# A change to a kernel

A Trainium2 kernel in raw Bass for eight cores. Each change is traced through the code before it is run; then its result is given, and at the end why.

## The inputs

From the reference program:

~~~python
D_MODEL = 1024
BATCH = 1
SEQ = 2048
DEPTH = 1
MEM_LEN = 256
EXPAND = 2
D_MIX = EXPAND * D_MODEL
D_CONV = 3 * D_MIX // 8
D_GMLP = 3 * D_MIX // 8
D_XATT = D_MIX - D_CONV - D_GMLP
N_XHEADS = 4
XHEAD_DIM = D_XATT // N_XHEADS
CONV_WIDTH = 31
N_CONV_GROUPS = D_CONV // 128
CHUNK = 128
GMLP_HEAD = 128
N_GMLP_HEADS = D_GMLP // GMLP_HEAD
ALPHA = (2.0 * DEPTH) ** 0.25
BETA = (8.0 * DEPTH) ** -0.25
LN_EPS = 1e-5
D_IN_PROJ = 3 * D_CONV + 3 * D_GMLP + 2 * D_XATT
kernel_name = "hybrid_conv_gmlp_memxattn_deepnorm"
_drawn_inputs = setup_inputs
def setup_inputs(seed: int = 0) -> dict:
    key = jax.random.key(seed)
    ks = jax.random.split(key, 20)
    f32 = jnp.float32
    L = DEPTH
    nrm = lambda k, shp: jax.random.normal(k, shp, f32)
    return {
        "x": nrm(ks[0], (BATCH, SEQ, D_MODEL)),
        "mem": nrm(ks[1], (BATCH, MEM_LEN, D_MODEL)),
        "w_in": nrm(ks[2], (L, D_MODEL, D_IN_PROJ)) * D_MODEL ** -0.5,
        "b_in": 0.02 * nrm(ks[3], (L, D_IN_PROJ)),
        "conv_w": nrm(ks[4], (L, CONV_WIDTH, D_CONV)) * CONV_WIDTH ** -0.5,
        "conv_b": 0.02 * nrm(ks[5], (L, D_CONV)),
        "conv_ln_g": 1.0 + 0.05 * nrm(ks[6], (L, D_CONV)),
        "conv_ln_b": 0.02 * nrm(ks[7], (L, D_CONV)),
        "gmlp_ln_g": 1.0 + 0.05 * nrm(ks[8], (L, D_GMLP)),
        "gmlp_ln_b": 0.02 * nrm(ks[9], (L, D_GMLP)),
        "gmlp_ws": nrm(ks[10], (L, N_GMLP_HEADS, CHUNK, CHUNK)) * CHUNK ** -0.5,
        "gmlp_bs": 1.0 + 0.05 * nrm(ks[11], (L, N_GMLP_HEADS, CHUNK)),
        "w_kv": nrm(ks[12], (L, D_MODEL, 2 * D_XATT)) * D_MODEL ** -0.5,
        "b_kv": 0.02 * nrm(ks[13], (L, 2 * D_XATT)),
        "w_out": nrm(ks[14], (L, D_MIX, D_MODEL)) * (D_MIX ** -0.5) * BETA,
        "b_out": 0.02 * nrm(ks[15], (L, D_MODEL)),
        "ln_g": 1.0 + 0.05 * nrm(ks[16], (L, D_MODEL)),
        "ln_b": 0.02 * nrm(ks[17], (L, D_MODEL)),
    }
def setup_inputs(seed=0):
    import zlib
    import numpy as np
    out = dict(_drawn_inputs(seed))
    spreads = {}
    factors = {'mem': 3.901,
     'b_in': 8.0,
     'conv_b': 8.0,
     'conv_ln_g': 22.166,
     'conv_ln_b': 59.451,
     'gmlp_ln_g': 37.279,
     'gmlp_ln_b': 198.394,
     'gmlp_bs': 25.392,
     'w_kv': 3.712,
     'b_kv': 49.342,
     'b_out': 18.961,
     'ln_b': 2.881}
    for name, (base, spread) in spreads.items():
        noise = np.random.default_rng([zlib.crc32(name.encode()), seed]).standard_normal(out[name].shape)
        drawn = base * np.exp(spread * noise) if base else spread * noise
        out[name] = __import__('jax').numpy.asarray(drawn.astype(out[name].dtype))
    for name, factor in factors.items():
        out[name] = (out[name] * factor).astype(out[name].dtype)
    return out
~~~

## The kernel

This version passes the check below. Parts that the changes do not touch are left out, as marked.

~~~python
from contextlib import ExitStack
import numpy as np
import concourse.bass as bass
from concourse import mybir
P = 128
CORES = 8
HALO = 32
F32 = mybir.dt.float32
F32R = mybir.dt.float32r
ACT = mybir.ActivationFunctionType
ALU = mybir.AluOpType
AX = mybir.AxisListType
def panel_order(n_out):
    order = []
    for p in range(3):
        order += [("glu", p), ("a", p)]
    order += [("k", 0), ("k", 1), ("q", 0), ("q", 1), ("x_gate", 0), ("x_gate", 1), ("mem_v", 0), ("mem_v", 1)]
    for kind in ("v", "u", "gmlp_gate", "conv_gate"):
        order += [(kind, p) for p in range(3)]
    return order + [("out", n) for n in range(n_out)]
FIRST = {"a": 0, "glu": 6, "conv_gate": 12, "u": 18, "v": 24, "gmlp_gate": 30, "q": 36, "x_gate": 40}
FIRST_KV = {"k": 0, "mem_v": 4}
Y_FIRST = [12, 14, 6, 8, 10, 0, 2, 4]
def layer(nc, x, x_rows, mem, weights, columns, ws, bias_rows, out_rows, out):
    KD, XW = x.shape[1:]
    OWN, D = x_rows.shape
    MEM = mem.shape[2]
    NH = ws.shape[1]
    DC = NH * P
    NG = DC // P
    DX = bias_rows.shape[1] - 2 * DC
    NX = DX // P
    T = OWN // P
    MC = MEM // P
    HALF = 512
    LAST, _, PW = weights.shape
    PC = PW // KD
    N_OUT = (2 * DC + DX) // PC
    IN = LAST - N_OUT
    NC_IN = (6 * DC + 2 * DX) // P
    KV = 2 * NX
    NV = NC_IN + KV + 5 * NG
    TAPS = (columns.shape[1] - NV - 1) // NG
    ALPHA = 2.0 ** 0.25
    EPS = 1e-5
    SCALE = float(P) ** -0.5
    C2 = DC // 2
    KH = KD // 2
    assert NG == 6 and NH == 6 and NX == 4 and KD == 8 and T == 2 and MC == 2 and D == 2 * HALF
    assert TAPS - 1 <= HALO and XW == HALO + OWN and OWN == PC and MEM == PC and PW == 2 * D
    panels = panel_order(N_OUT)
    assert len(panels) == LAST
    first, y_first = FIRST, Y_FIRST
    GATES = 3
    WARM = 18
    LATE = 3
    side = {9: [("row_sum", 0)], 10: [("score", 0)], 11: [("score", 1)], 14: [("p_turn", 0)], 15: [("p_turn", 1)],
            16: [("attend", 0)], 17: [("attend", 1)], 21: [("mix", 0)], 22: [("mix", 1)], 23: [("mix", 2)],
            IN: [("c_turn", 0), ("c_turn", 1)], IN + 1: [("c_spread", 0)]}
    PAIR_USES = [s for j in sorted(side) for s in side[j]]
    use_of = {k: u for u, k in enumerate(PAIR_USES)}
    tap_ops = iter([(g, k) for g in range(NG) for k in range(TAPS + 1)])
    TAP_COUNTS = [9, 9, 9, 9, 9, 10, 10, 10, 9, 8, 9, 13, 12, 10, 9, 9, 11, 9, 8, 4, 4, 2]
    assert sum(TAP_COUNTS) == NG * (TAPS + 1)
    tap_plan = {2 + i: [next(tap_ops) for _ in range(n)] for i, n in enumerate(TAP_COUNTS)}
    WR = 3
    PIECES = {0: (1, 1, 2, 2, 1, 1), 1: (2, 2, 2, 2), 2: (4, 4)}
    XQ = len(PIECES[0])
    pieces_of = lambda j: len(PIECES[j]) if j in PIECES else 1
    pieces_to = lambda j: sum(pieces_of(i) for i in range(j + 1))
    k_piece = lambda j, n: slice(sum(PIECES[j][:n]), sum(PIECES[j][:n + 1]))
    def piece(j, n, part="all"):
        k = k_piece(j, n) if j in PIECES else slice(0, KD)
        at, width = k.start * PC, (k.stop - k.start) * PC
        cut = at + (3 * width // 8 if j < 5 or j == LAST - 1 else 7 * width // 8 if j < IN else 6 * width // 8)
        return {"all": slice(at, at + width), "gpsimd": slice(at, cut), "vector": slice(cut, at + width)}[part]
    OUT_PARTS = [(t, slice(half * HALF, (half + 1) * HALF)) for t in range(T) for half in range(2)]
    APART = OUT_PARTS[1]
    QUARTER = HALF // 2
    LAST_QUARTERS = [slice(HALF + q * QUARTER, HALF + (q + 1) * QUARTER) for q in range(2)]
    ctx = ExitStack()
    with ctx:
        def sb(name, shape, dt=F32, where=ctx):
            return where.enter_context(nc.sbuf_tensor(name, shape, dt))
        def sem(name):
            return ctx.enter_context(nc.semaphore(name))
        PS = ctx.enter_context(nc.psum_tensor("banks", [P, 8, HALF], F32))
# ... lines 88 to 101 left out
        ident = sb("ident", [P, P])
# ... lines 103 to 108 left out
        N_LN = 3 * T
        bn = sb("bn", [P, N_LN, 4, 6])
        mv = sb("mean_var", [P, N_LN, 2])
        ve = sb("var_eps", [P, N_LN])
        rstd = sb("rstd", [P, N_LN])
# ... lines 114 to 121 left out
        ws_low = sb("ws_lower", [P, NH, P], F32, early)
        early.close()
        yp = sb("y_split", [P, N_OUT, 2, 2 * OWN], F32R)
        early = ExitStack()
        kt = sb("k_split", [P, 2, NX, MEM], F32R, early)
        early.close()
        mixed = sb("mix_scaled", [P, 2, 2, T, P])
        gated = sb("gate_tmp", [P, GATES, 2, OWN])
        early = ExitStack()
        x_hi = sb("x_hi", [P, KD, XW], F32R, early)
        x_lo = sb("x_lo", [P, KD, XW], F32R, early)
        early.close()
        out_bc = sb("out_rows", [P, 3, D])
# ... lines 135 to 142 left out
        vec_col = lambda k, c: cols[:, NC_IN + KV + k * NG + c:NC_IN + KV + k * NG + c + 1]
        CONV_B, CONV_G, CONV_BETA, GMLP_G, GMLP_BETA = range(5)
# ... lines 145 to 148 left out
        PAIR = 2 * 2 * MC * OWN
        p_part = lambda part, p: qpv[:, p * PAIR + part * PAIR // 2:p * PAIR + (part + 1) * PAIR // 2].rearrange(
            "p (h c s) -> p h c s", h=2, c=MC)
        q_part = lambda part, hd: qpv[:, PAIR + (hd * 2 + part) * OWN:PAIR + (hd * 2 + part + 1) * OWN]
        v_part = lambda part, t: qpv[:, (part * T + t) * DC:(part * T + t + 1) * DC]
        y_part = lambda part, n: yp[:, n, part, :].rearrange("p (c s) -> p c s", c=2)
        y_pair = lambda n: y[:, y_first[n]:y_first[n] + 2, :]
        c_norm = h[:, :, 0:OWN]
        def pair_of(kind, i):
            p = use_of[(kind, i)] % 2
            return PS[:, 2 * p:2 * p + 2, :]
        def bank_of(j, c=0):
            if j < 6:
                return PS[:, 4 + (2 * j + c) % 3, 0:XW]
            return PS[:, 4 + (j - 6) % 3, :].rearrange("p (c s) -> p c s", c=2)
        out_bank = lambda t, half: PS[:, ((6, 4), (5, 7))[t][half], :]
        quarter_bank = lambda q: out_bank(0, q)[:, 0:QUARTER]
        acc = [PS[:, 7, k * OWN:(k + 1) * OWN] for k in range(2)]
        mix_sums = lambda p: pair_of("mix", p).rearrange("p a (t n s) -> p a t n s", t=T, n=2)
        x_landed = [sem(f"x{n}_landed") for n in range(XQ)]
        mem_landed, rows_landed = sem("memory_landed"), sem("residual_landed")
        w_landed = [sem(f"w_landed{s}") for s in range(WR)]
        piece_landed = {(j, n): sem(f"panel{j}_piece{n}_landed") for j in PIECES for n in range(pieces_of(j))}
        cols_landed, ws_landed = sem("columns_landed"), sem("ws_landed")
        bias_landed, out_rows_landed = sem("bias_rows_landed"), sem("out_rows_landed")
        stored = sem("out_stored")
# ... lines 175 to 187 left out
        vm_added, vm_hi, vm_split = sem("memory_v_biased"), sem("memory_v_hi"), sem("memory_v_split")
        v_added, v_ready = sem("v_biased"), sem("v_ready")
        ln_stats, ln_mean, ln_var, ln_rstd = sem("ln_stats"), sem("ln_mean_var"), sem("ln_var_eps"), sem("ln_rstd")
        v_normed, vn_hi = sem("v_normed"), sem("v_norm_hi")
        vn_split = [sem("v_norm_split_by_gpsimd"), sem("v_norm_split_by_vector")]
        u_ready, gg_ready, gate_ready = sem("u_ready"), sem("gmlp_gate_ready"), sem("conv_gate_ready")
        mix_done, mix_scaled, mix_gated = sem("mixed"), sem("mix_scaled"), sem("mix_times_u")
        scored, max_ready, nmax_ready = sem("scored"), sem("score_max_ready"), sem("neg_max_ready")
        exp_done, inv_ready = sem("exp_done"), sem("inv_sums_ready")
        p_ready = sem("probs_ready")
        p_turned, p_hi, p_split = sem("probs_turned"), sem("probs_hi"), sem("probs_split")
        pv_done, attended = sem("pv_done"), sem("attended")
        c_turned, c_widened, c_spread = sem("conv_turned"), sem("conv_moments_wide"), sem("conv_moments_spread")
        c_centred, c_normed, c_act = sem("conv_centred"), sem("conv_normed"), sem("conv_activated")
        gate_used = sem("gate_tmp_used")
        y_hi_ready, y_split = sem("y_hi_ready"), sem("y_split_ready")
# ... lines 204 to 206 left out
        LN_V, LN_C, LN_O = 0, T, 2 * T
        STATS_V, STATS_C = 3 * T, 3 * T + 2 * T
        def landed(j, n):
            if j in PIECES:
                return piece_landed[j, n], 16
            return w_landed[j % WR], 16 * sum(i not in PIECES for i in range(j % WR, j + 1, WR))
        def bank_released(j):
            kind, p = panels[j]
            return {"glu": (sig_ready, 2 * (p + 1)), "a": (h_raw, 2 * (p + 1)), "k": (k_split, 2 * (p + 1)),
                    "q": (q_split, 2 * (p + 1)), "x_gate": (x_gate_ready, 2 * (p + 1)), "mem_v": (vm_added, p + 1),
                    "v": (v_added, p + 1), "u": (u_ready, 2 * (p + 1)), "gmlp_gate": (gg_ready, 2 * (p + 1)),
                    "conv_gate": (gate_ready, 2 * (p + 1))}[kind]
        def chunk_released(n):
            kind, p = panels[n // 2]
            return (sig_ready if kind == "glu" else h_raw), 2 * p + n % 2 + 1
        def pair_released(u):
            kind, i = PAIR_USES[u]
            return {"row_sum": (bias_ready, NH), "score": (exp_done, i + 1), "p_turn": (p_split, i + 1),
                    "attend": (attended, i + 1), "mix": (mix_scaled, 4 * (i + 1)),
                    "c_turn": (ln_stats, STATS_V + 2 * (i + 1)), "c_spread": (c_normed, 1)}[kind]
        def y_final(n):
            return (attended, n + 1) if n < 2 else (gate_used, n - 1)
        block = ctx.enter_context(nc.Block())
        @block.sync
        def _(sp):
            def load_piece(j, n):
                e = piece(j, n)
                sp.dma_start(wstage[:, j % WR, e], weights[j][:, e]).then_inc(landed(j, n)[0], 16)
            def load_w(j):
                if j >= WR:
                    sp.wait_ge(w_lo_pool, pieces_to(j - WR))
                    sp.wait_ge(w_lo_dve, pieces_to(j - WR))
                for n in range(pieces_of(j)):
                    load_piece(j, n)
# ... lines 241 to 263 left out
            for n, (t, e) in enumerate(OUT_PARTS):
                if (t, e) == APART:
                    sp.wait_ge(apart_done, 1)
                else:
                    sp.wait_ge(ln_done, sum(part != APART for part in OUT_PARTS[:n + 1]))
                sp.dma_start(out[t * P:(t + 1) * P, e], rows[:, t, e]).then_inc(stored, 16)
            sp.wait_ge(stored, len(OUT_PARTS) * 16)
        @block.tensor
        def _(pe):
            def product(dst, terms):
                for n, (w, v) in enumerate(terms):
                    m = pe.matmul(dst, w, v, start=(n == 0), stop=(n == len(terms) - 1))
                return m
            def three(w, v, steps):
                return [(w(a, k), v(b, k)) for k in range(steps) for a, b in ((0, 0), (0, 1), (1, 0))]
# ... lines 279 to 329 left out
            def side_stage(kind, i):
# ... lines 331 to 366 left out
                elif kind == "mix":
                    for split in vn_split:
                        pe.wait_ge(split, 1)
                    for c in range(2):
                        hd = 2 * i + c
                        for t in range(T):
                            m = product(mix_sums(i)[:, c, t, :, :],
                                        [(v_part(a, t)[:, hd * P:(hd + 1) * P], wst[:, :, hd, :]) for a in range(2)])
                    m.then_inc(mix_done, 1)
                elif kind == "c_turn":
                    pe.wait_ge(conv_summed, NG)
                    for c in range(NG):
                        m = pe.transpose(dst[:, c // 3, c % 3 * P:(c % 3 + 1) * P],
                                         c_norm[:, c, i * P:(i + 1) * P], ident[:])
                    m.then_inc(c_turned, 1)
                elif kind == "c_spread":
                    pe.wait_ge(c_widened, 2)
                    for n in range(2):
                        for t in range(T):
                            m = pe.transpose(dst[:, 0, (n * T + t) * P:(n * T + t + 1) * P], mixed[:, 0, n, t, :], ident[:])
                    m.then_inc(c_spread, 1)
            def project_out(n, t, e, d, first_n=0, last_n=N_OUT - 1):
                s = (IN + n) % WR
                panel = whl[:, s, :, :].rearrange("p h (c n) -> p h c n", c=2)
                for c in range(2):
                    yh, yl = (y_part(a, n)[:, c, t * P:(t + 1) * P] for a in range(2))
                    wh, wl = (panel[:, b, c, e] for b in range(2))
                    pe.matmul(d, yh, wh, start=(n == first_n and c == 0), stop=False)
                    pe.matmul(d, yh, wl, start=False, stop=False)
                    m = pe.matmul(d, yl, wh, start=False, stop=(n == last_n and c == 1))
                return m
            def project_half(n, t, half):
                last_n = N_OUT - LATE - 1 if (t, half) == (T - 1, 1) else N_OUT - 1
                return project_out(n, t, slice(half * HALF, (half + 1) * HALF), out_bank(t, half), last_n=last_n)
            def out_operands(n):
                pe.wait_ge(w_lo_pool, pieces_to(IN + n))
                pe.wait_ge(w_lo_dve, pieces_to(IN + n))
                pe.wait_ge(y_split, n + 1)
            pe.wait_ge(const_ready, 1)
            for n in range(WARM):
# ... lines 407 to 437 left out
        def _(act):
            def hi_piece(j, n):
                e = piece(j, n)
                act.wait_ge(*landed(j, n))
                act.copy(whl[:, j % WR, 0, e], wstage[:, j % WR, e]).then_inc(w_hi, 1)
            def weight_hi(j):
                if j >= WR:
                    act.wait_ge(panel_done, j - WR + 1)
                for n in range(pieces_of(j)):
                    hi_piece(j, n)
            def evacuate(j):
# ... lines 449 to 456 left out
                for c in range(2):
# ... lines 458 to 467 left out
                    if kind == "k":
                        act.activation(kt[:, 0, 2 * p + c, :], src, ACT.Identity, bias=bias).then_inc(k_hi, 1)
                    elif kind == "q":
                        act.activation(q_part(0, 2 * p + c), src, ACT.Identity, bias=bias).then_inc(q_hi, 1)
                    elif kind == "x_gate":
                        act.activation(y[:, 12 + 2 * p + c, :], src, ACT.Silu, bias=bias).then_inc(x_gate_ready, 1)
                    elif kind == "u":
                        act.activation(y[:, 6 + 2 * p + c, :], src, ACT.Gelu_apprx_tanh, bias=bias).then_inc(u_ready, 1)
                    elif kind == "gmlp_gate":
                        act.activation(gated[:, p, c, :], src, ACT.Silu, bias=bias).then_inc(gg_ready, 1)
                    else:
                        act.activation(y[:, 2 * p + c, :], src, ACT.Silu, bias=bias).then_inc(gate_ready, 1)
            def x_hi_piece(n):
                k = k_piece(0, n)
                act.wait_ge(x_landed[n], 16)
                act.copy(x_hi[:, k, :], x_stage[:, k, :]).then_inc(x_hi_ready, 1)
            def exponentials(i):
                act.wait_ge(nmax_ready, i + 1)
                for c in range(2):
                    for t in range(T):
                        hd = 2 * i + c
                        m = act.activation(probs[:, i, c * T + t, :], pair_of("score", i)[:, c, t * MEM:(t + 1) * MEM],
                                           ACT.Exp, bias=nmx[:, hd, t:t + 1], scale=SCALE, accum_out=sums[:, hd, t:t + 1])
                m.then_inc(exp_done, 1)
            def normalise_probs(i):
                act.wait_ge(inv_ready, i + 1)
                for n in range(2 * T):
                    hd, t = 2 * i + n // T, n % T
                    m = act.activation(probs[:, i, n, :], probs[:, i, n, :], ACT.Identity, scale=inv[:, hd, t:t + 1])
                m.then_inc(p_ready, 1)
            def memory_v_hi(p):
                act.wait_ge(vm_added, p + 1)
                act.copy(vm[:, 0, :, p * PC:(p + 1) * PC], vm_full(p)).then_inc(vm_hi, 1)
            def probs_hi(i):
                act.wait_ge(p_turned, i + 1)
                act.copy(p_part(0, i), pair_of("p_turn", i).rearrange("p h (c s) -> p h c s", c=MC)).then_inc(p_hi, 1)
            def v_norm_hi(t):
                act.wait_ge(v_normed, t + 1)
                act.wait_ge(pv_done, 2)
                act.copy(v_part(0, t), v_act[:, t, :]).then_inc(vn_hi, 1)
            def y_hi(n):
                act.wait_ge(*y_final(n))
                act.copy(y_part(0, n), y_pair(n)).then_inc(y_hi_ready, 1)
            def conv_silu(p):
                act.wait_ge(c_normed, 1)
                act.wait_ge(gate_used, p + 1)
                for c in range(2):
                    g = 2 * p + c
                    act.activation(gated[:, p, c, :], c_norm[:, g, :], ACT.Silu, bias=vec_col(CONV_BETA, g),
                                   scale=vec_col(CONV_G, g)).then_inc(c_act, 1)
            act.wait_ge(const_ready, 1)
            act.activation(primed[:], ones[:, 0:1].bitcast(F32), ACT.Sigmoid)
            for n in range(XQ):
                x_hi_piece(n)
                hi_piece(0, n)
# ... lines 523 to 527 left out
            for j in range(IN):
# ... lines 529 to 537 left out
                if j == 2:
                    act.wait_ge(mem_landed, 16)
                    for k in (slice(0, KH), slice(KH, KD)):
                        act.copy(mem_parts[:, 0, k, :], mem_stage[:, k, :]).then_inc(mem_hi, 1)
                elif j == 6:
                    act.wait_ge(msk, 1)
                    act.copy(wst[:, 0, :, :], ws_low[:]).then_inc(ws_hi, 1)
                elif j == 11:
                    exponentials(0)
# ... lines 547 to 553 left out
                    y_hi(0)
                elif j == 18:
                    y_hi(1)
                elif j == 19:
                    for t in range(T):
                        v_norm_hi(t)
                elif j in (24, 25):
                    y_hi(j - 22)
            y_hi(4)
            weight_hi(IN + WR)
            weight_hi(IN + WR + 1)
            conv_silu(0)
            conv_silu(1)
            y_hi(5)
# ... lines 568 to 576 left out
            act.activation(rows[:, t, e], rows[:, t, e], ACT.Identity,
                           scale=rstd[:, LN_O + t:LN_O + t + 1]).then_inc(apart_scaled, 1)
        @block.gpsimd
        def _(pool):
            def weight_lo(j):
                for n in range(pieces_of(j)):
                    e = piece(j, n, "gpsimd")
                    pool.wait_ge(w_hi, pieces_to(j - 1) + n + 1)
                    pool.tensor_tensor(whl[:, j % WR, 1, e], wstage[:, j % WR, e], whl[:, j % WR, 0, e].bitcast(F32),
                                       ALU.subtract).then_inc(w_lo_pool, 1)
            def inv_std(count, n, width):
                pool.wait_ge(ln_var, count)
                pool.tensor_tensor(rstd[:, n:n + width], ve[:, n:n + width], neg_half[:, 0:width], ALU.pow).then_inc(ln_rstd, 1)
            pool.memset(ident[:], 0.0).then_inc(idr, 1)
            pool.memset(neg_half[:], -0.5)
            pool.wait_ge(idr, 1)
            pool.affine_select(out=ident[:], in_=ident[:], compare_op=ALU.not_equal, fill=1.0, base=0,
                               pattern=[[-1, P]], channel_multiplier=1).then_inc(idr, 1)
            for j in range(WR):
                weight_lo(j)
            for j in range(IN):
                if j == 3:
                    pool.wait_ge(mem_hi, 1)
                    pool.tensor_tensor(mem_parts[:, 1, 0:KH, :], mem_stage[:, 0:KH, :], mem_parts[:, 0, 0:KH, :].bitcast(F32),
                                       ALU.subtract).then_inc(mem_split[0], 1)
                weight_lo(j + WR)
                if j == 5:
                    pool.wait_ge(ws_landed, 16)
                    pool.affine_select(out=ws_low[:], in_=ws_nat[:], compare_op=ALU.is_ge, fill=0.0, base=0,
                                       pattern=[[0, NH], [1, P]], channel_multiplier=-1).then_inc(msk, 1)
                elif j == 7:
                    pool.wait_ge(ws_hi, 1)
                    pool.tensor_tensor(wst[:, 1, :, :], ws_low[:], wst[:, 0, :, :].bitcast(F32), ALU.subtract).then_inc(ws_split, 1)
                elif j in (12, 13):
                    p = j - 12
                    pool.wait_ge(vm_hi, p + 1)
                    e = slice(p * PC, (p + 1) * PC)
                    pool.tensor_tensor(vm[:, 1, :, e], vm_full(p), vm[:, 0, :, e].bitcast(F32),
                                       ALU.subtract).then_inc(vm_split, 1)
                elif j == 18:
                    inv_std(1, LN_V, T)
                elif j == 19:
                    pool.wait_ge(vn_hi, 1)
                    pool.tensor_tensor(v_part(1, 0), v_act[:, 0, :], v_part(0, 0).bitcast(F32),
                                       ALU.subtract).then_inc(vn_split[0], 1)
                elif 21 <= j < 24:
                    p = j - 21
                    pool.wait_ge(mix_scaled, 4 * (p + 1))
                    pool.wait_ge(u_ready, 2 * (p + 1))
                    u = y[:, 6 + 2 * p:8 + 2 * p, :]
                    pool.tensor_tensor(u, mixed[:, p % 2].rearrange("p c t s -> p c (t s)"), u, ALU.mult).then_inc(mix_gated, 1)
                elif j == 25:
                    inv_std(2, LN_C, T)
            for j in range(IN + WR, LAST):
                weight_lo(j)
            for t in range(T):
                inv_std(3 + t, LN_O + t, 1)
                if t == APART[0]:
                    e = APART[1]
                    pool.wait_ge(apart_scaled, 1)
                    pool.tensor_tensor(rows[:, t, e], rows[:, t, e], lnb_bc[:, e], ALU.add).then_inc(apart_done, 1)
        @block.vector
        def _(dve):
            def lo_piece(j, n):
                e = piece(j, n, "vector")
                dve.wait_ge(w_hi, pieces_to(j - 1) + n + 1)
                dve.tensor_tensor(whl[:, j % WR, 1, e], wstage[:, j % WR, e], whl[:, j % WR, 0, e].bitcast(F32),
                                  ALU.subtract).then_inc(w_lo_dve, 1)
            def weight_lo(j):
                for n in range(pieces_of(j)):
                    lo_piece(j, n)
            def x_lo_piece(n):
                k = k_piece(0, n)
                dve.wait_ge(x_hi_ready, n + 1)
                dve.tensor_tensor(x_lo[:, k, :], x_stage[:, k, :], x_hi[:, k, :].bitcast(F32), ALU.subtract).then_inc(x_split, 1)
            def evacuate(j):
                kind, p = panels[j]
                if kind == "a":
                    for c in range(2):
                        g = 2 * p + c
                        dve.wait_ge(*((half_done, j + 1) if c == 0 else (panel_done, j + 1)))
                        dve.wait_ge(sig_ready, g + 1)
                        dve.scalar_tensor_tensor(h[:, g, :], bank_of(j, c), b_in_col(first["a"] + g), sig(p)[:, c, :],
                                                 ALU.add, ALU.mult).then_inc(h_raw, 1)
                    dve.wait_ge(h_raw, 2 * (p + 1))
                    old = h[:, 2 * p:2 * p + 2, 0:HALO]
                    dve.tensor_scalar(old, old, keep_col, None, ALU.mult).then_inc(h_ready, 1)
                elif kind in ("k", "q"):
                    hi, split = (k_hi, k_split) if kind == "k" else (q_hi, q_split)
                    dve.wait_ge(hi, 2 * (p + 1))
                    for c in range(2):
# ... lines 668 to 672 left out
                        dve.scalar_tensor_tensor(part(1), bank_of(j)[:, c, :], bias, part(0).bitcast(F32),
                                                 ALU.add, ALU.subtract).then_inc(split, 1)
                elif kind == "mem_v":
                    dve.wait_ge(panel_done, j + 1)
                    dve.wait_ge(bias_landed, 16)
                    dve.tensor_tensor(vm_full(p), bank_of(j), bmv_bc[:, p * PC:(p + 1) * PC].rearrange(
                        "p (o e) -> p o e", o=1).to_broadcast([P, MC, PC]), ALU.add).then_inc(vm_added, 1)
                elif kind == "v":
                    dve.wait_ge(panel_done, j + 1)
                    dve.wait_ge(vm_split, 2)
                    dve.tensor_tensor(v_act[:, :, p * PC:(p + 1) * PC], bank_of(j), bv_bc[:, p * PC:(p + 1) * PC].rearrange(
                        "p (o e) -> p o e", o=1).to_broadcast([P, T, PC]), ALU.add).then_inc(v_added, 1)
            def gmlp_gate(p):
                dve.wait_ge(gg_ready, 2 * (p + 1))
                dve.wait_ge(mix_gated, p + 1)
                y_p = y[:, 6 + 2 * p:8 + 2 * p, :]
                dve.tensor_tensor(y_p, y_p, gated[:, p], ALU.mult).then_inc(gate_used, 1)
            def tap(g, k):
                if k == TAPS:
                    dve.wait_ge(tap_done, TAPS * (g + 1))
                    dve.tensor_tensor(c_norm[:, g, :], acc[1], even_sum[:], ALU.add).then_inc(conv_summed, 1)
                    return
                src, w = h[:, g, HALO - TAPS + 1 + k:HALO - TAPS + 1 + k + OWN], cw[:, g, k:k + 1]
                if k == 0:
                    dve.wait_ge(h_ready, g // 2 + 1)
                    if g > 0:
                        dve.wait_ge(conv_summed, g)
                    dve.tensor_scalar(acc[0], src, w, vec_col(CONV_B, g), ALU.mult, ALU.add).then_inc(tap_done, 1)
                elif k == 1:
                    dve.tensor_scalar(acc[1], src, w, None, ALU.mult).then_inc(tap_done, 1)
                else:
                    dve.wait_ge(tap_done, TAPS * g + k - 1)
                    dve.scalar_tensor_tensor(even_sum[:] if k == TAPS - 1 else acc[k % 2], src, w, acc[k % 2],
                                             ALU.mult, ALU.add).then_inc(tap_done, 1)
            def moments(n, count, parts, stats):
                dve.wait_ge(ln_stats, stats)
                for t in range(T):
                    dve.bn_aggr(mv[:, n + t, :], bn[:, n + t, 0:parts, :]).then_inc(ln_mean, 1)
                dve.wait_ge(ln_mean, count)
                dve.tensor_scalar(ve[:, n:n + T], mv[:, n:n + T, 1], EPS, None, ALU.add).then_inc(ln_var, 1)
            def v_statistics(p):
                dve.wait_ge(v_ready, p + 1)
                for t in range(T):
                    dve.bn_stats(bn[:, LN_V + t, p, :], v_act[:, t, p * PC:(p + 1) * PC]).then_inc(ln_stats, 1)
            def score_max(i):
                dve.wait_ge(scored, i + 1)
                two = slice(2 * i, 2 * i + 2)
                dve.tensor_reduce(mx[:, two, :].rearrange("p h t -> p (h t)"),
                                  pair_of("score", i).rearrange("p a (t m) -> p (a t) m", t=T), AX.X, ALU.max).then_inc(max_ready, 1)
                dve.wait_ge(max_ready, i + 1)
                dve.tensor_scalar(nmx[:, two, :], mx[:, two, :], -SCALE, None, ALU.mult).then_inc(nmax_ready, 1)
            def inverse_sums(i):
                dve.wait_ge(exp_done, i + 1)
                dve.reciprocal(inv[:, 2 * i:2 * i + 2, :], sums[:, 2 * i:2 * i + 2, :]).then_inc(inv_ready, 1)
            def probs_lo(i):
                dve.wait_ge(p_hi, i + 1)
                dve.tensor_tensor(p_part(1, i), pair_of("p_turn", i).rearrange("p h (c s) -> p h c s", c=MC),
                                  p_part(0, i).bitcast(F32), ALU.subtract).then_inc(p_split, 1)
            def attention_gate(i):
                dve.wait_ge(pv_done, i + 1)
                dve.wait_ge(x_gate_ready, 2 * (i + 1))
                y_p = y[:, 12 + 2 * i:14 + 2 * i, :]
                dve.tensor_tensor(y_p, pair_of("attend", i)[:, 0, :].rearrange("p (c s) -> p c s", c=2), y_p,
                                  ALU.mult).then_inc(attended, 1)
            def mix_scale(p):
                dve.wait_ge(mix_done, p + 1)
                if p >= 2:
                    dve.wait_ge(mix_gated, p - 1)
                for n in range(2):
                    for c in range(2):
                        hd = 2 * p + c
                        dst = mixed[:, p % 2, c]
                        if n == 0:
                            dve.scalar_tensor_tensor(dst, mix_sums(p)[:, c, :, 0, :], vec_col(GMLP_G, hd),
                                                     mix_bias[:, hd:hd + 1, :].to_broadcast([P, T, P]),
                                                     ALU.mult, ALU.add).then_inc(mix_scaled, 1)
                        else:
                            dve.wait_ge(mix_scaled, 4 * p + c + 1)
                            dve.scalar_tensor_tensor(dst, mix_sums(p)[:, c, :, 1, :], vec_col(GMLP_G, hd), dst,
                                                     ALU.mult, ALU.add).then_inc(mix_scaled, 1)
            def y_lo(n):
                dve.wait_ge(y_hi_ready, n + 1)
                dve.tensor_tensor(y_part(1, n), y_pair(n), y_part(0, n).bitcast(F32), ALU.subtract).then_inc(y_split, 1)
            def conv_gate(p):
                dve.wait_ge(c_act, 2 * (p + 1))
                dve.wait_ge(gate_ready, 2 * (p + 1))
                y_p = y[:, 2 * p:2 * p + 2, :]
                dve.tensor_tensor(y_p, y_p, gated[:, p], ALU.mult).then_inc(gate_used, 1)
            dve.memset(ones[:].bitcast(F32), 1.0).then_inc(const_ready, 1)
            for n in range(XQ):
                x_lo_piece(n)
                lo_piece(0, n)
            for j in range(1, WR):
                weight_lo(j)
            dve.wait_ge(cols_landed, 16)
            for j in range(IN):
# ... lines 769 to 772 left out
                if j == 3:
                    dve.wait_ge(mem_hi, 2)
                    dve.tensor_tensor(mem_parts[:, 1, KH:KD, :], mem_stage[:, KH:KD, :], mem_parts[:, 0, KH:KD, :].bitcast(F32),
                                      ALU.subtract).then_inc(mem_split[1], 1)
                elif j in (10, 11):
                    score_max(j - 10)
                if j == 10:
                    dve.wait_ge(row_sum, 1)
                    dve.wait_ge(bias_landed, 16)
                    for hd in range(NH):
                        dve.scalar_tensor_tensor(mix_bias[:, hd, :],
                                                 pair_of("row_sum", 0)[:, hd // 3, hd % 3 * P:(hd % 3 + 1) * P],
                                                 vec_col(GMLP_BETA, hd), bs_bc[:, hd * P:(hd + 1) * P],
                                                 ALU.mult, ALU.add).then_inc(bias_ready, 1)
                elif j == 12:
                    inverse_sums(0)
# ... lines 789 to 801 left out
                elif j == 18:
                    y_lo(0)
                    dve.wait_ge(ln_rstd, 1)
                    for t in range(T):
                        dve.tensor_scalar(v_act[:, t, :], v_act[:, t, :], mv[:, LN_V + t, 0:1], rstd[:, LN_V + t:LN_V + t + 1],
                                          ALU.subtract, ALU.mult).then_inc(v_normed, 1)
                elif j == 19:
                    y_lo(1)
                    dve.wait_ge(vn_hi, 2)
                    dve.tensor_tensor(v_part(1, 1), v_act[:, 1, :], v_part(0, 1).bitcast(F32),
                                      ALU.subtract).then_inc(vn_split[1], 1)
                if 21 <= j < 24:
                    mix_scale(j - 21)
                if 22 <= j < 25:
                    gmlp_gate(j - 22)
                if j == 25:
                    y_lo(2)
                if j == 1:
                    weight_lo(WR)
                if j > 0:
                    weight_lo(j + WR)
                for g, k in taps[len(taps) // 2:]:
                    tap(g, k)
            y_lo(3)
            y_lo(4)
            for t in range(T):
                dve.wait_ge(c_turned, t + 1)
                for n in range(2):
                    dve.bn_stats(bn[:, LN_C + t, n, :], pair_of("c_turn", t)[:, n, 0:C2]).then_inc(ln_stats, 1)
            moments(LN_C, 2 * T, 2, STATS_C)
            dve.tensor_copy(mixed[:, 0, 0], mv[:, LN_C:LN_C + T, 0:1].to_broadcast([P, T, P])).then_inc(c_widened, 1)
            dve.wait_ge(ln_rstd, 2)
            dve.tensor_copy(mixed[:, 0, 1], rstd[:, LN_C:LN_C + T].rearrange("p (t o) -> p t o", o=1)
                            .to_broadcast([P, T, P])).then_inc(c_widened, 1)
            weight_lo(IN + WR)
            dve.wait_ge(c_spread, 1)
            spread = pair_of("c_spread", 0)[:, 0:1, :].rearrange("p o (n s) -> p o n s", n=2)
            dve.tensor_tensor(c_norm, c_norm, spread[:, :, 0, :].to_broadcast([P, NG, OWN]), ALU.subtract).then_inc(c_centred, 1)
            dve.wait_ge(c_centred, 1)
            dve.tensor_tensor(c_norm, c_norm, spread[:, :, 1, :].to_broadcast([P, NG, OWN]), ALU.mult).then_inc(c_normed, 1)
            weight_lo(IN + WR + 1)
            conv_gate(0)
# ... lines 844 to 851 left out
            for t in range(T):
                dve.scalar_tensor_tensor(rows[:, t, :], rows[:, t, :], ALPHA, bout_bc, ALU.mult, ALU.add).then_inc(res_ready, 1)
            for j in range(IN + WR + 3, LAST):
                weight_lo(j)
# ... lines 856 to 860 left out
            for t in range(T):
# ... lines 862 to 867 left out
                for part, (e, bank) in enumerate(parts):
                    dve.wait_ge(out_ready, 1 if t == 0 else part + 2)
                    if e == LAST_QUARTERS[0]:
                        dve.wait_ge(res_summed, 1)
# ... lines 872 to 877 left out
                dve.wait_ge(ln_stats, n_stats)
                dve.bn_aggr(mv[:, n, :], bn[:, n, 0:D // width, :]).then_inc(ln_mean, 1)
                dve.wait_ge(ln_mean, 2 * T + t + 1)
                dve.tensor_scalar(ve[:, n:n + 1], mv[:, n, 1:2], EPS, None, ALU.add).then_inc(ln_var, 1)
# ... lines 882 to 891 left out
def kernel(x, mem, w_in, b_in, conv_w, conv_b, conv_ln_g, conv_ln_b, gmlp_ln_g, gmlp_ln_b, gmlp_ws, gmlp_bs,
# ... lines 893 to 897 left out
    S, D = x.shape
    own = S // CORES
    DC, DX = conv_w.shape[1], w_kv.shape[1] // 2
    PC = 2 * P
    def k_first(v):
        return v.reshape(-1, P, v.shape[1]).transpose(1, 0, 2)
    def panel(kind, p):
        if kind == "out":
            return k_first(w_out[Y_FIRST[p] * P:Y_FIRST[p] * P + PC])
        w, c = (w_kv, FIRST_KV[kind]) if kind in FIRST_KV else (w_in, FIRST[kind])
        return k_first(w[:, c * P + p * PC:c * P + (p + 1) * PC])
# ... lines 909 to 933 left out
    args = [nc.dram_tensor(n, arrays[0][n].shape, mybir.dt.from_np(arrays[0][n].dtype), kind="ExternalInput").ap()
            for n in ("in_x", "in_x_rows", "in_mem", "in_weights", "in_columns", "in_ws", "in_bias_rows", "in_out_rows")]
    out = nc.dram_tensor("out_y", (own, D), F32, kind="ExternalOutput").ap()
# ... lines 937 to 940 left out
~~~

## The check

Each version is built for the chip and then run in the instruction-level simulator with its race detector on. The run must end, and the outputs must be finite and agree with the reference within bounds. A version can fail by a data race, a semaphore race, a deadlock, NaN or inf, wrong values, a read of memory that it has not written, or a refusal by the build. The simulator fills memory that was never written with NaN and refuses most reads of bytes that still belong to an earlier tile. The race detector takes semaphore waits and drains, with what follows from them, as order. Queue order serves between TensorE's matmuls and transposes, except in the row-tile case below; on another engine it does not order a compute instruction's write after an earlier compute instruction's read, whatever the distance. It also counts as data races, when nothing orders them, two engines on one PSUM bank and 32-partition quadrant, reads included; two matmuls from different row tiles of one tiling mode into one bank and quadrant; and two Pool instructions in which different Q7 cores both read or both write the same 16 partitions, the cores being counted from each operand's start partition. A wait on an engine's compute instruction covers its earlier compute instructions. Most reads of SBUF or PSUM bytes last written under another tensor's name are refused, padding included.

## Change 1, to the kernel above

~~~diff
--- before.py
+++ after.py
@@ -50,12 +50,12 @@
     assert TAPS - 1 <= HALO and XW == HALO + OWN and OWN == PC and MEM == PC and PW == 2 * D
     panels = panel_order(N_OUT)
     assert len(panels) == LAST
-    first, y_first = FIRST, Y_FIRST
+    first = FIRST
     GATES = 3
     WARM = 18
     LATE = 3
     side = {9: [("row_sum", 0)], 10: [("score", 0)], 11: [("score", 1)], 14: [("p_turn", 0)], 15: [("p_turn", 1)],
-            16: [("attend", 0)], 17: [("attend", 1)], 21: [("mix", 0)], 22: [("mix", 1)], 23: [("mix", 2)],
+            16: [("attend", 0)], 17: [("attend", 1)], 21: [("mix", 0)], 22: [("mix", 1)], 24: [("mix", 2)],
             IN: [("c_turn", 0), ("c_turn", 1)], IN + 1: [("c_spread", 0)]}
     PAIR_USES = [s for j in sorted(side) for s in side[j]]
     use_of = {k: u for u, k in enumerate(PAIR_USES)}
@@ -125,7 +125,8 @@
         early = ExitStack()
         kt = sb("k_split", [P, 2, NX, MEM], F32R, early)
         early.close()
-        mixed = sb("mix_scaled", [P, 2, 2, T, P])
+        wide = sb("conv_moments", [P, 2, T, P])
+        half_mixed = sb("half_mixed", [P, 2, T, P])
         gated = sb("gate_tmp", [P, GATES, 2, OWN])
         early = ExitStack()
         x_hi = sb("x_hi", [P, KD, XW], F32R, early)
@@ -152,7 +153,7 @@
         q_part = lambda part, hd: qpv[:, PAIR + (hd * 2 + part) * OWN:PAIR + (hd * 2 + part + 1) * OWN]
         v_part = lambda part, t: qpv[:, (part * T + t) * DC:(part * T + t + 1) * DC]
         y_part = lambda part, n: yp[:, n, part, :].rearrange("p (c s) -> p c s", c=2)
-        y_pair = lambda n: y[:, y_first[n]:y_first[n] + 2, :]
+        y_flat = lambda part, n: yp[:, n, part, :].rearrange("p (c t s) -> p c t s", c=2, t=T)
         c_norm = h[:, :, 0:OWN]
         def pair_of(kind, i):
             p = use_of[(kind, i)] % 2
@@ -165,6 +166,12 @@
         quarter_bank = lambda q: out_bank(0, q)[:, 0:QUARTER]
         acc = [PS[:, 7, k * OWN:(k + 1) * OWN] for k in range(2)]
         mix_sums = lambda p: pair_of("mix", p).rearrange("p a (t n s) -> p a t n s", t=T, n=2)
+        conv_out = lambda p: PS[:, (2, 3, 1)[p], :]
+        def y_bank(n):
+            if 2 <= n < 5:
+                return mix_sums(n - 2)[:, :, :, 0, :]
+            flat = pair_of("attend", n)[:, 0, :] if n < 2 else conv_out(n - 5)
+            return flat.rearrange("p (c t s) -> p c t s", c=2, t=T)
         x_landed = [sem(f"x{n}_landed") for n in range(XQ)]
         mem_landed, rows_landed = sem("memory_landed"), sem("residual_landed")
         w_landed = [sem(f"w_landed{s}") for s in range(WR)]
@@ -191,7 +198,7 @@
         v_normed, vn_hi = sem("v_normed"), sem("v_norm_hi")
         vn_split = [sem("v_norm_split_by_gpsimd"), sem("v_norm_split_by_vector")]
         u_ready, gg_ready, gate_ready = sem("u_ready"), sem("gmlp_gate_ready"), sem("conv_gate_ready")
-        mix_done, mix_scaled, mix_gated = sem("mixed"), sem("mix_scaled"), sem("mix_times_u")
+        mix_done, mix_scaled, u_gated = sem("mixed"), sem("mix_scaled"), sem("u_times_gate")
         scored, max_ready, nmax_ready = sem("scored"), sem("score_max_ready"), sem("neg_max_ready")
         exp_done, inv_ready = sem("exp_done"), sem("inv_sums_ready")
         p_ready = sem("probs_ready")
@@ -222,7 +229,7 @@
         def pair_released(u):
             kind, i = PAIR_USES[u]
             return {"row_sum": (bias_ready, NH), "score": (exp_done, i + 1), "p_turn": (p_split, i + 1),
-                    "attend": (attended, i + 1), "mix": (mix_scaled, 4 * (i + 1)),
+                    "attend": (y_split, i + 1), "mix": (y_split, i + 3),
                     "c_turn": (ln_stats, STATS_V + 2 * (i + 1)), "c_spread": (c_normed, 1)}[kind]
         def y_final(n):
             return (attended, n + 1) if n < 2 else (gate_used, n - 1)
@@ -383,7 +390,7 @@
                     pe.wait_ge(c_widened, 2)
                     for n in range(2):
                         for t in range(T):
-                            m = pe.transpose(dst[:, 0, (n * T + t) * P:(n * T + t + 1) * P], mixed[:, 0, n, t, :], ident[:])
+                            m = pe.transpose(dst[:, 0, (n * T + t) * P:(n * T + t + 1) * P], wide[:, n, t, :], ident[:])
                     m.then_inc(c_spread, 1)
             def project_out(n, t, e, d, first_n=0, last_n=N_OUT - 1):
                 s = (IN + n) % WR
@@ -507,13 +514,12 @@
                 act.copy(v_part(0, t), v_act[:, t, :]).then_inc(vn_hi, 1)
             def y_hi(n):
                 act.wait_ge(*y_final(n))
-                act.copy(y_part(0, n), y_pair(n)).then_inc(y_hi_ready, 1)
+                act.copy(y_flat(0, n), y_bank(n)).then_inc(y_hi_ready, 1)
             def conv_silu(p):
                 act.wait_ge(c_normed, 1)
-                act.wait_ge(gate_used, p + 1)
                 for c in range(2):
                     g = 2 * p + c
-                    act.activation(gated[:, p, c, :], c_norm[:, g, :], ACT.Silu, bias=vec_col(CONV_BETA, g),
+                    act.activation(conv_out(p)[:, c * OWN:(c + 1) * OWN], c_norm[:, g, :], ACT.Silu, bias=vec_col(CONV_BETA, g),
                                    scale=vec_col(CONV_G, g)).then_inc(c_act, 1)
             act.wait_ge(const_ready, 1)
             act.activation(primed[:], ones[:, 0:1].bitcast(F32), ACT.Sigmoid)
@@ -557,8 +563,8 @@
                 elif j == 19:
                     for t in range(T):
                         v_norm_hi(t)
-                elif j in (24, 25):
-                    y_hi(j - 22)
+                elif j in (22, 23):
+                    y_hi(j - 20)
             y_hi(4)
             weight_hi(IN + WR)
             weight_hi(IN + WR + 1)
@@ -621,10 +627,10 @@
                                        ALU.subtract).then_inc(vn_split[0], 1)
                 elif 21 <= j < 24:
                     p = j - 21
-                    pool.wait_ge(mix_scaled, 4 * (p + 1))
+                    pool.wait_ge(gg_ready, 2 * (p + 1))
                     pool.wait_ge(u_ready, 2 * (p + 1))
                     u = y[:, 6 + 2 * p:8 + 2 * p, :]
-                    pool.tensor_tensor(u, mixed[:, p % 2].rearrange("p c t s -> p c (t s)"), u, ALU.mult).then_inc(mix_gated, 1)
+                    pool.tensor_tensor(u, gated[:, p], u, ALU.mult).then_inc(u_gated, 1)
                 elif j == 25:
                     inv_std(2, LN_C, T)
             for j in range(IN + WR, LAST):
@@ -683,10 +689,10 @@
                     dve.tensor_tensor(v_act[:, :, p * PC:(p + 1) * PC], bank_of(j), bv_bc[:, p * PC:(p + 1) * PC].rearrange(
                         "p (o e) -> p o e", o=1).to_broadcast([P, T, PC]), ALU.add).then_inc(v_added, 1)
             def gmlp_gate(p):
-                dve.wait_ge(gg_ready, 2 * (p + 1))
-                dve.wait_ge(mix_gated, p + 1)
-                y_p = y[:, 6 + 2 * p:8 + 2 * p, :]
-                dve.tensor_tensor(y_p, y_p, gated[:, p], ALU.mult).then_inc(gate_used, 1)
+                dve.wait_ge(u_gated, p + 1)
+                dve.wait_ge(mix_scaled, 4 * (p + 1))
+                u = y[:, 6 + 2 * p:8 + 2 * p, :].rearrange("p c (t s) -> p c t s", t=T)
+                dve.tensor_tensor(y_bank(p + 2), y_bank(p + 2), u, ALU.mult).then_inc(gate_used, 1)
             def tap(g, k):
                 if k == TAPS:
                     dve.wait_ge(tap_done, TAPS * (g + 1))
@@ -731,33 +737,30 @@
             def attention_gate(i):
                 dve.wait_ge(pv_done, i + 1)
                 dve.wait_ge(x_gate_ready, 2 * (i + 1))
-                y_p = y[:, 12 + 2 * i:14 + 2 * i, :]
-                dve.tensor_tensor(y_p, pair_of("attend", i)[:, 0, :].rearrange("p (c s) -> p c s", c=2), y_p,
-                                  ALU.mult).then_inc(attended, 1)
+                gate = y[:, 12 + 2 * i:14 + 2 * i, :].rearrange("p c (t s) -> p c t s", t=T)
+                dve.tensor_tensor(y_bank(i), y_bank(i), gate, ALU.mult).then_inc(attended, 1)
             def mix_scale(p):
                 dve.wait_ge(mix_done, p + 1)
-                if p >= 2:
-                    dve.wait_ge(mix_gated, p - 1)
                 for n in range(2):
                     for c in range(2):
                         hd = 2 * p + c
-                        dst = mixed[:, p % 2, c]
+                        part = half_mixed[:, c]
                         if n == 0:
-                            dve.scalar_tensor_tensor(dst, mix_sums(p)[:, c, :, 0, :], vec_col(GMLP_G, hd),
+                            dve.scalar_tensor_tensor(part, mix_sums(p)[:, c, :, 0, :], vec_col(GMLP_G, hd),
                                                      mix_bias[:, hd:hd + 1, :].to_broadcast([P, T, P]),
                                                      ALU.mult, ALU.add).then_inc(mix_scaled, 1)
                         else:
                             dve.wait_ge(mix_scaled, 4 * p + c + 1)
-                            dve.scalar_tensor_tensor(dst, mix_sums(p)[:, c, :, 1, :], vec_col(GMLP_G, hd), dst,
+                            dve.scalar_tensor_tensor(y_bank(p + 2)[:, c], mix_sums(p)[:, c, :, 1, :], vec_col(GMLP_G, hd), part,
                                                      ALU.mult, ALU.add).then_inc(mix_scaled, 1)
             def y_lo(n):
                 dve.wait_ge(y_hi_ready, n + 1)
-                dve.tensor_tensor(y_part(1, n), y_pair(n), y_part(0, n).bitcast(F32), ALU.subtract).then_inc(y_split, 1)
+                dve.tensor_tensor(y_flat(1, n), y_bank(n), y_flat(0, n).bitcast(F32), ALU.subtract).then_inc(y_split, 1)
             def conv_gate(p):
                 dve.wait_ge(c_act, 2 * (p + 1))
                 dve.wait_ge(gate_ready, 2 * (p + 1))
-                y_p = y[:, 2 * p:2 * p + 2, :]
-                dve.tensor_tensor(y_p, y_p, gated[:, p], ALU.mult).then_inc(gate_used, 1)
+                gate = y[:, 2 * p:2 * p + 2, :].rearrange("p c (t s) -> p c t s", t=T)
+                dve.tensor_tensor(y_bank(p + 5), y_bank(p + 5), gate, ALU.mult).then_inc(gate_used, 1)
             dve.memset(ones[:].bitcast(F32), 1.0).then_inc(const_ready, 1)
             for n in range(XQ):
                 x_lo_piece(n)
@@ -810,28 +813,34 @@
                     dve.wait_ge(vn_hi, 2)
                     dve.tensor_tensor(v_part(1, 1), v_act[:, 1, :], v_part(0, 1).bitcast(F32),
                                       ALU.subtract).then_inc(vn_split[1], 1)
-                if 21 <= j < 24:
-                    mix_scale(j - 21)
-                if 22 <= j < 25:
-                    gmlp_gate(j - 22)
-                if j == 25:
+                if j == 21:
+                    mix_scale(0)
+                elif j == 22:
+                    gmlp_gate(0)
+                    mix_scale(1)
+                elif j == 23:
                     y_lo(2)
+                    gmlp_gate(1)
+                elif j == 24:
+                    y_lo(3)
+                    mix_scale(2)
+                elif j == 25:
+                    gmlp_gate(2)
                 if j == 1:
                     weight_lo(WR)
                 if j > 0:
                     weight_lo(j + WR)
                 for g, k in taps[len(taps) // 2:]:
                     tap(g, k)
-            y_lo(3)
             y_lo(4)
             for t in range(T):
                 dve.wait_ge(c_turned, t + 1)
                 for n in range(2):
                     dve.bn_stats(bn[:, LN_C + t, n, :], pair_of("c_turn", t)[:, n, 0:C2]).then_inc(ln_stats, 1)
             moments(LN_C, 2 * T, 2, STATS_C)
-            dve.tensor_copy(mixed[:, 0, 0], mv[:, LN_C:LN_C + T, 0:1].to_broadcast([P, T, P])).then_inc(c_widened, 1)
+            dve.tensor_copy(wide[:, 0], mv[:, LN_C:LN_C + T, 0:1].to_broadcast([P, T, P])).then_inc(c_widened, 1)
             dve.wait_ge(ln_rstd, 2)
-            dve.tensor_copy(mixed[:, 0, 1], rstd[:, LN_C:LN_C + T].rearrange("p (t o) -> p t o", o=1)
+            dve.tensor_copy(wide[:, 1], rstd[:, LN_C:LN_C + T].rearrange("p (t o) -> p t o", o=1)
                             .to_broadcast([P, T, P])).then_inc(c_widened, 1)
             weight_lo(IN + WR)
             dve.wait_ge(c_spread, 1)
~~~

### Trace

**1. The hunks.**
- `y_first` goes. `mix 2` moves from stage 23 to stage 24 in `side`.
- `mixed` is replaced by `wide` and `half_mixed`.
- `y_pair` is replaced by `y_flat`. `conv_out` (banks 2, 3, 1) and `y_bank` (PSUM views) are added.
- `mix_gated` becomes `u_gated`. The release of `attend` becomes `(y_split, i + 1)` and of `mix` `(y_split, i + 3)`.
- `c_spread` transposes `wide`.
- `y_hi` reads `y_bank`. `conv_silu` writes `conv_out` and loses its `gate_used` wait. `y_hi(2)` and `y_hi(3)` move to j = 22, 23.
- GpSimd multiplies `gated` into `u`.
- `gmlp_gate`, `attention_gate`, `mix_scale`, `y_lo` and `conv_gate` work in PSUM. The VectorE loop is reordered.
- The widened moments go to `wide`.

**2. Space and aliases.** `mixed` took 2·2·2·128·4 = 4096 bytes. `wide` and `half_mixed` take 2048 each, so `gated` keeps its offset. The bytes still lie over `k_split`. The first `half_mixed` write, at j = 21, waits `mix_done` from TensorE, after the score matmuls that read `kt`. `wide` is written in both halves (`wide[:, 0]`, `wide[:, 1]`) before `pe.wait_ge(c_widened, 2)`. No read meets bytes under another name.

**3. Which pair each use takes.** In `PAIR_USES`: row_sum 0, score 1–2, p_turn 3–4, attend 5–6, mix 7–9, c_turn 10–11, c_spread 12. Moving mix 2 to stage 24 keeps this order.
- `attend 0` pair 1 (bank 2 used), `attend 1` pair 0 (bank 0 used).
- `mix 0` pair 1, `mix 1` pair 0, `mix 2` pair 1.
- `c_turn 0` pair 0, `c_turn 1` pair 1, `c_spread` pair 0, writing `dst[:, 0]`, bank 0 only.

**4. Shapes and operands.** `mix_sums(p)[:, :, :, 0, :]` is [P, 2, 2, 128]. The flat 512 columns split as c, t, s to the same shape, and so do `y_flat` and the rearranged `u` and `gate`. `y_bank(p + 2)[:, c]` and `half_mixed[:, c]` are both [P, 2, 128]. The Trainium skill (PSUM page) lets VectorE take at most one PSUM tensor input and requires 4-byte writes. `gmlp_gate`, `attention_gate`, `conv_gate` and `y_lo` each pair one PSUM input with one SBUF input. `mix_scale` reads PSUM plus `mix_bias` or `half_mixed`, both SBUF. All PSUM writes are F32. The GpSimd product has `gated[:, p]` and `u`, both in SBUF.

**5. `half_mixed` has one slot for three heads' pairs: is a write ordered after the old read?** `mix_scale(0)` ends at `mix_scaled` 4, its n = 1 operations reading both parts. At j = 22 `gmlp_gate(0)` first does `dve.wait_ge(mix_scaled, 4 * (p + 1))`, value 4, then `mix_scale(1)` writes. At j = 23 `gmlp_gate(1)` waits for 8 before `mix_scale(2)` at j = 24. Both overwrites come behind a wait on the readers' completion.

**6. In-place sums inside `mix_scale`.** The n = 1 operation writes slot 0 of bank c, which the n = 0 operation read. For p = 1, c = 0 the wait is `4 * p + c + 1` = 5, the first operation of that p; for c = 1 it is 6. This covers both the read of slot 0 and the write of `part`. `gmlp_gate` then waits for all four before it reads the result.

**7. Does TensorE overwrite a pair whose result still lies there?** `side_stage`'s wait line is left out; it is taken to use `pair_released`, which changes here.
- mix 0 follows attend 0: `y_split` 1, from `y_lo(0)` at j = 18.
- mix 1 follows attend 1: `y_split` 2, at j = 19.
- mix 2 follows mix 0: `y_split` 3, `y_lo(2)` at j = 23.
- c_turn 0 follows mix 1: `y_split` 4, `y_lo(3)` at j = 24.
- c_turn 1 follows mix 2: `y_split` 5, `y_lo(4)` after the loop.

Each `y_lo(n)` waits `y_hi_ready` n + 1, so the ScalarE read is covered too.

**8. Deadlock through the new order?** Panels 20–22 are the gmlp gates.
- j = 21: GpSimd needs `gg_ready` 2 (ScalarE 20), `u_ready` 2 and, in `weight_lo(24)`, ScalarE 21. VectorE's `mix_scale(0)` needs mix 0.
- j = 22: `gmlp_gate(0)` gives `gate_used` 1, which releases ScalarE's `y_hi(2)`. `mix_scale(1)` needs mix 1, whose pair is free since `y_split` 2.
- j = 23: `y_lo(2)` needs `y_hi(2)` from ScalarE 22. `gmlp_gate(1)` gives `gate_used` 2, releasing `y_hi(3)`.
- j = 24: `y_lo(3)` needs ScalarE 23. `mix_scale(2)` needs mix 2 at TensorE 24, which needs `y_split` 3 from j = 23. At the old stage 23 that wait would also have been met later; nothing loops back.
- j = 25: `gmlp_gate(2)` gives 3. ScalarE's `y_hi(4)` comes right after its loop, ahead of `weight_hi(IN + WR)`, and `y_lo(4)` follows, releasing c_turn 1.

Even if `weight_hi(25)` stands after `y_hi(2)` on ScalarE, the `gate_used` that it waits for precedes VectorE's `weight_lo(25)`. No cycle appears in the printed lines.

**9. Bank conflicts between ScalarE and VectorE.** The PSUM page says that any two engines on one bank and quadrant collide, reads included.
- `y_hi(0)` reads bank 2; the second attention gate works on bank 0.
- During `y_hi(2)` on banks 2, 3 VectorE is in `mix_scale(1)` on banks 0, 1, then waits in `y_lo(2)`.
- During `y_hi(3)` on 0, 1 VectorE's next PSUM pair access is `y_lo(3)`, which waits for it; the taps use bank 7.
- During `y_hi(4)` on 2, 3 VectorE waits at `y_lo(4)`, while TensorE may write c_turn 0 into 0, 1.

These pairs stay apart.

**10. `conv_silu` without `gate_used`.** That wait guarded `gated`, which it no longer writes. The new targets are banks 2, 3 and 1. `act.wait_ge(c_normed, 1)` stands behind the `bn_stats` reads of both c_turn pairs, the reads of bank 0 and all earlier `y_lo`. `conv_gate(p)` waits `c_act` 2(p + 1), so both halves of its bank are written. While it works on bank 2, `conv_silu(1)` is on bank 3. `y_hi(5)` waits `gate_used` 4, which is three gmlp gates plus `conv_gate(0)`. Later calls are left out. The named output banks are 4–7, so they do not meet 1–3.

**11. `gated` and `y` readers.** GpSimd reads `gated[:, p]` after `gg_ready` 2(p + 1), and writes `u` after `u_ready`. VectorE reads `u` after `u_gated` p + 1. `conv_gate` keeps `gate_ready`, `attention_gate` keeps `x_gate_ready`. Values are products of the same three factors: (mix + bias), u and gate, so only rounding order changes. `Y_FIRST` still orders the out weights in `kernel`, and n = 0, 1 attention, 2–4 gmlp, 5–7 conv match chunks 12, 14, 6, 8, 10, 0, 2, 4.

**12. Weighing.** No fault has been found. The riskiest new access is mix 2 and the c_turn transposes overwriting banks that now hold finished results; `"mix": (y_split, i + 3)` with `dve.wait_ge(y_hi_ready, n + 1)` closes it. What remains is a removed name used in a left-out line, which the printed lines do not suggest. The forecast is that the version passes.

Verdict before the run: it passes the check (chance of passing: 87 in 100).

### Result

The version passed the check. It also gave the right result on a Trainium2 chip.

## Why change 1 passed

A near version deadlocked:

~~~text
DeadlockException: Deadlock detected!
simulate(): machine quiescent with 22 timeline(s) still parked — deadlock:
  core 0 I-154: parked on SemWait { wait: SyncWait { sync_type: semaphore, id: 143, ant_name: Some("panel_done"), wait_mode: sem_ge_imm, wait_value: Some(26), wait_reg: None }, receive_overhead_ns: 0 }
  core 0 I-1563: parked on SemWait { wait: SyncWait { sync_type: semaphore, id: 193, ant_name: Some("y_split_ready"), wait_mode: sem_ge_imm, wait_value: Some(3), wait_reg: None }, receive_overhead_ns: 12 }
[cut]
~~~

From that version to this one:

~~~diff
--- before.py
+++ after.py
@@ -56,5 +56,5 @@
     LATE = 3
     side = {9: [("row_sum", 0)], 10: [("score", 0)], 11: [("score", 1)], 14: [("p_turn", 0)], 15: [("p_turn", 1)],
-            16: [("attend", 0)], 17: [("attend", 1)], 21: [("mix", 0)], 22: [("mix", 1)], 23: [("mix", 2)],
+            16: [("attend", 0)], 17: [("attend", 1)], 21: [("mix", 0)], 22: [("mix", 1)], 24: [("mix", 2)],
             IN: [("c_turn", 0), ("c_turn", 1)], IN + 1: [("c_spread", 0)]}
     PAIR_USES = [s for j in sorted(side) for s in side[j]]
@@ -564,6 +564,6 @@
                     for t in range(T):
                         v_norm_hi(t)
-                elif j in (24, 25):
-                    y_hi(j - 22)
+                elif j in (22, 23):
+                    y_hi(j - 20)
             y_hi(4)
             weight_hi(IN + WR)
@@ -814,10 +814,17 @@
                     dve.tensor_tensor(v_part(1, 1), v_act[:, 1, :], v_part(0, 1).bitcast(F32),
                                       ALU.subtract).then_inc(vn_split[1], 1)
-                if 21 <= j < 24:
-                    mix_scale(j - 21)
-                if 22 <= j < 25:
-                    gmlp_gate(j - 22)
-                if j == 25:
+                if j == 21:
+                    mix_scale(0)
+                elif j == 22:
+                    gmlp_gate(0)
+                    mix_scale(1)
+                elif j == 23:
                     y_lo(2)
+                    gmlp_gate(1)
+                elif j == 24:
+                    y_lo(3)
+                    mix_scale(2)
+                elif j == 25:
+                    gmlp_gate(2)
                 if j == 1:
                     weight_lo(WR)
@@ -826,5 +833,4 @@
                 for g, k in taps[len(taps) // 2:]:
                     tap(g, k)
-            y_lo(3)
             y_lo(4)
             for t in range(T):
~~~

Results now stay in PSUM, so a pair is free for TensorE only when its low half has been taken: `"mix": (y_split, i + 3)`. `mix 2` reuses the pair of `mix 0` and so needs `y_split` 3, which `y_lo(2)` gives. That chain is the easiest place to break, and this rule comes from the code.

In the near version `mix 2` stood at stage 23, while VectorE called `mix_scale(2)` at j = 23 and `y_lo(2)` only at j = 25. TensorE waits for `y_split` 3; VectorE waits in `dve.wait_ge(mix_done, p + 1)` for 3, ahead of `y_lo(2)`. The message prints a wait on `y_split_ready` for 3. Its engine is not named, but it is likely TensorE at `mix 2`: `panel_done` 26 is also still missing, so the projections are not finished and `out_operands(2)` has not been reached. VectorE's wait on `mix_done` is not among the printed lines; it follows from the code.

Here `mix_scale(2)` stands at j = 24, after `y_lo(2)` at j = 23. That call needs `y_hi(2)`, now at ScalarE j = 22, which needs `gate_used` 1 from `gmlp_gate(0)` at VectorE j = 22. So the release no longer lies behind its own consumer. `y_lo(3)`, at j = 24 ahead of `mix_scale(2)`, likewise gives `c_turn 0` its `y_split` 4.

The trace in hindsight. The forecast was right. Steps 7 and 8 decided it: they give `mix 2` its `y_split` 3 from `y_lo(2)` at j = 23 and run j = 21 to 25 without a cycle. The remark in step 8 that "At the old stage 23 that wait would also have been met later" is not run for the new VectorE order; the deadlocked version combined stage 23 with the old order. Step 7 rested on the left-out wait line of `side_stage`, and step 8 on the unseen place of `weight_hi` in ScalarE's loop. Step 10 left later `conv_silu` calls open. The pass settles these for the simulator, and the separate chip run gave the right result.

To carry over. When results stay in a PSUM pair and its release moves to a later step, check on every engine's queue that the releasing call stands ahead of the wait for the stage that reuses the pair.
